# Layer with two half-step FFNs around an LRU and SSD mixer

A Trainium2 kernel in raw Bass, and a series of changes to it. Each change is traced through the code, then its result is given.

The kernel runs three blocks in turn: `first_half_step`, `mixer` and `last_half_step`, with `end_of_block` clearing the semaphores between them. In each block the sync engine loads weight units, the Pool engine splits them into high and low parts, and the tensor engine multiplies them with the split activations into two PSUM bank sets. The scalar engine evaluates activation functions and issues some of the DMAs, while the vector engine does norms, residuals, convolutions and the scan. Activations sit in `x` and `o.xn`, with `o.tmp` as scratch, and the mixer passes tiles to the last block through the DRAM tensor `d.mixed`. Within a block, order between engines and DMAs comes from explicit semaphore counts, and `drain` orders dependent vector instructions.

## The inputs

The reference program's inputs, by name, type and shape:

~~~text
x_prompt: float32 [1, 1024, 1024]
x_sample: float32 [8, 1, 1024]
state_lru_conv: float32 [1, 8, 3, 1024]
state_lru_h: float32 [1, 8, 1024]
state_ssd_conv: float32 [1, 8, 3, 1536]
state_ssd_h: float32 [1, 8, 16, 64, 128]
ffn1_norm: float32 [1, 1024]
ffn1_w_gate: float32 [1, 1024, 2816]
ffn1_w_up: float32 [1, 1024, 2816]
ffn1_w_down: float32 [1, 2816, 1024]
mix_norm: float32 [1, 1024]
w_in: float32 [1, 1024, 4624]
lru_conv_w: float32 [1, 4, 1024]
lru_conv_b: float32 [1, 1024]
lru_gate_a_w: float32 [1, 16, 64, 64]
lru_gate_a_b: float32 [1, 1024]
lru_gate_x_w: float32 [1, 16, 64, 64]
lru_gate_x_b: float32 [1, 1024]
lru_lambda: float32 [1, 1024]
lru_out_norm: float32 [1, 1024]
ssd_conv_w: float32 [1, 4, 1536]
ssd_conv_b: float32 [1, 1536]
ssd_dt_bias: float32 [1, 16]
ssd_a_log: float32 [1, 16]
ssd_d: float32 [1, 16]
ssd_norm: float32 [1, 1024]
w_out: float32 [1, 2048, 1024]
ffn2_norm: float32 [1, 1024]
ffn2_w_gate: float32 [1, 1024, 2816]
ffn2_w_up: float32 [1, 1024, 2816]
ffn2_w_down: float32 [1, 2816, 1024]
final_norm: float32 [1024]
~~~

## The kernel

This version passes the check below. Parts that the changes do not touch are left out, as marked.

~~~python
from contextlib import ExitStack
import concourse.bass as bass
from concourse import mybir
F32 = mybir.dt.float32
F32R = mybir.dt.float32r
ALU = mybir.AluOpType
ACT = mybir.ActivationFunctionType
AX_X = mybir.AxisListType.X
P = 128
PROMPT, DEC = 1024, 8
T = PROMPT + DEC
CHUNKS = 3
CH = T // CHUNKS
DM, DFF = 1024, 2816
KT = DM // P
FT = DFF // P
HEADS, HD, GROUPS, NST = 16, 64, 2, 128
GH = HEADS // GROUPS
QC = 128
NCH = PROMPT // QC
XT = 12
TAPS = 4
HIST = TAPS - 1
EPS = 1e-6
LRU_C = 8.0
FFN_BLOCKS = [(0, 8), (8, 8), (16, 6)]
V_FFN1, V_MIX, V_FFN2, V_FINAL, V_LRU, V_SSD, V_D = (KT * n for n in range(7))
V_COLS = 7 * KT
PAR_TAP, PAR_BIAS, PAR_GA, PAR_GX, PAR_LAM, PAR_NEG = 0, 4, 5, 6, 7, 8
PARS = 9
CT = XT + KT
class Units:
    def __init__(self):
        self.n = 0
    def pair(self, i, s):
        return i * 2 + (self.n + s)
# ... lines 37 to 43 left out
def loop(eng, n, body):
    if n == 1:
        body(0)
    else:
        with eng.Fori(0, n) as i:
            body(i)
class Weights:
    def __init__(self, nc, ctx, o, tag):
        def sem(name):
            return o.semaphore(nc, f"{tag}_{name}")
        self.nc = nc
        self.raw = [ctx.enter_context(nc.sbuf_tensor(f"{tag}_w_raw{s}", [P, KT * P], F32)) for s in range(2)]
        self.hi = [ctx.enter_context(nc.sbuf_tensor(f"{tag}_w_hi{s}", [P, KT * P], F32R)) for s in range(2)]
        self.lo = [ctx.enter_context(nc.sbuf_tensor(f"{tag}_w_lo{s}", [P, KT * P], F32R)) for s in range(2)]
        self.landed = [sem(f"weights_landed{s}") for s in range(2)]
        self.split = sem("weights_split")
        self.used = sem("unit_products_done")
        self.turn, self.load_turn = sem("split_turn"), sem("load_turn")
# ... lines 62 to 67 left out
    def split_unit(self, pool, units, i, s, nk):
# ... lines 69 to 77 left out
        pool.tensor_tensor(self.lo[s][:, 0:n], self.raw[s][:, 0:n], self.hi[s][:, 0:n].bitcast(F32),
                           ALU.subtract).then_inc(self.split, 1)
    def products(self, pe, units, i, s, bank_set, x_hi, x_lo, nk, hooks=None, ready=None):
        u = units.pair(i, s)
        pe.wait_ge(self.split, u + 1)
        for k in range(nk):
# ... lines 84 to 88 left out
            for n, (w, x) in enumerate(((w_hi, x_hi), (w_hi, x_lo), (w_lo, x_hi))):
                for c in range(CHUNKS):
                    last = pe.matmul(bank_set[:, c, 0:CH], w, x[:, k, c * CH:(c + 1) * CH],
                                     start=(k == 0 and n == 0), stop=(k == nk - 1 and n == 2))
        last.then_inc(self.used, 1)
def whole(bank_set):
    return bank_set[:, 0:CHUNKS, 0:CH]
def cut(x):
    return x.rearrange("p (c t) -> p c t", c=CHUNKS)
class Norm:
    def __init__(self, nc, sem, tag, x, tmp, total, scale, ones, vecs, bank_set, eps):
        self.x, self.tmp, self.total, self.scale = x, tmp, total, scale
        self.ones, self.vecs, self.bank_set, self.eps = ones, vecs, bank_set, eps
        self.squared = sem(f"{tag}_squared")
        self.added = sem(f"{tag}_square_added")
        self.summed = sem(f"{tag}_squares_summed")
        self.rooted = sem(f"{tag}_root_taken")
        self.done = sem(f"{tag}_normed")
        self.stored = [sem(f"{tag}_stored{n}") for n in range(2)]
    def scalar(self, act):
        for k in range(KT):
            if k >= 2:
                act.wait_ge(self.added, k - 1)
            act.activation(self.tmp[k % 2][:], self.x[:, k, :], ACT.Square).then_inc(self.squared, 1)
        act.wait_ge(self.summed, 1)
        act.activation(cut(self.scale[:]), whole(self.bank_set), ACT.Sqrt, bias=self.eps[:, 0:1],
                       scale=1.0 / DM).then_inc(self.rooted, 1)
    def tensor(self, pe):
        pe.wait_ge(self.added, KT)
        for c in range(CHUNKS):
            last = pe.matmul(self.bank_set[:, c, 0:CH], self.ones[:], self.total[:, c * CH:(c + 1) * CH],
                             start=True, stop=True)
        last.then_inc(self.summed, 1)
    def vector(self, dve, gain, hi=None, lo=None):
        for k in range(KT):
            dve.wait_ge(self.squared, k + 1)
            if k == 0:
                dve.tensor_copy(self.total[:], self.tmp[0][:]).then_inc(self.added, 1)
            else:
                dve.drain()
                dve.tensor_tensor(self.total[:], self.total[:], self.tmp[k % 2][:], ALU.add).then_inc(self.added, 1)
        dve.wait_ge(self.rooted, 1)
        dve.reciprocal(self.scale[:], self.scale[:])
        for k in range(KT):
            dve.drain()
            normed = self.tmp[k % 2]
            if hi is None and k >= 2:
                dve.wait_ge(self.stored[k % 2], 16 * (k // 2))
            last = dve.scalar_tensor_tensor(normed[:], self.x[:, k, :], self.vecs[:, gain + k:gain + k + 1],
                                            self.scale[:], ALU.mult, ALU.mult)
            if hi is None:
                last.then_inc(self.done, 1)
            else:
                dve.drain()
                split_rows(dve, normed, hi[:, k, :], lo[:, k, :]).then_inc(self.done, 1)
def split_rows(dve, x, hi, lo):
    dve.tensor_copy(hi, x[:])
    dve.drain()
    return dve.tensor_tensor(lo, x[:], hi.bitcast(F32), ALU.subtract)
class Ffn:
    def __init__(self, sem, tag, weights, x, xn, h, tmp, sets):
        self.w, self.x, self.xn, self.h, self.tmp, self.sets = weights, x, xn, h, tmp, sets
        self.set_read = [sem(f"{tag}_bank_set_read{s}") for s in range(2)]
        self.hidden = sem(f"{tag}_hidden_split")
        self.hidden_made = 0
    def sync(self, sp, units, gate_up, down):
        for first, n in FFN_BLOCKS:
            def load_gate_up(i):
                for s in range(2):
                    self.w.load(sp, units, i, s, gate_up[(i + first) * 2 + s], KT)
            first_then_loop(sp, n, load_gate_up)
            units.n += 2 * n
            def load_down(i):
                for s in range(2):
                    self.w.load(sp, units, i, s, down[i * 2 + s, :, first * P:(first + n) * P], n)
            loop(sp, KT // 2, load_down)
            units.n += KT
    def pool(self, pool, units):
        for first, n in FFN_BLOCKS:
            for pairs, nk in ((n, KT), (KT // 2, n)):
                def split_pair(i):
                    for s in range(2):
                        self.w.split_unit(pool, units, i, s, nk)
                first_then_loop(pool, pairs, split_pair)
                units.n += 2 * pairs
    def wait_set(self, pe, units, i, s):
        v = units.pair_of_set(i)
        if not (isinstance(v, int) and v == 0):
            pe.wait_ge(self.set_read[s], v)
    def tensor(self, pe, units, normed):
        (x_hi, x_lo), (h_hi, h_lo) = self.xn, self.h
        hidden = 0
        for b, (first, n) in enumerate(FFN_BLOCKS):
            def gate_up(i):
                for s in range(2):
                    self.wait_set(pe, units, i, s)
                    ready = None
                    if b == 0 and isinstance(i, int) and s == 0:
                        def ready(k):
                            pe.wait_ge(normed, k + 1)
                    self.w.products(pe, units, i, s, self.sets[s], x_hi, x_lo, KT, ready=ready)
            first_then_loop(pe, n, gate_up)
            units.n += 2 * n
            hidden += n
            pe.wait_ge(self.hidden, hidden)
            def down(i):
                for s in range(2):
                    self.wait_set(pe, units, i, s)
# ... lines 197 to 199 left out
    def scalar(self, act, units):
        for first, n in FFN_BLOCKS:
            def gate(i):
                v = units.pair_of_set(i)
                act.wait_ge(self.w.used, units.pair(i, 0) + 1)
                if not (isinstance(v, int) and v == 0):
                    act.wait_ge(self.set_read[1], v)
                act.activation(cut(self.tmp[0][:]), whole(self.sets[0]), ACT.Silu).then_inc(self.set_read[0], 1)
            first_then_loop(act, n, gate)
            units.n += 2 * n + KT
    def vector(self, dve, units):
        (h_hi, h_lo) = self.h
        for first, n in FFN_BLOCKS:
            def hidden(i):
# ... lines 214 to 218 left out
                dve.drain()
                split_rows(dve, self.tmp[1], h_hi[:, i, :], h_lo[:, i, :]).then_inc(self.hidden, 1)
            first_then_loop(dve, n, hidden)
            units.n += 2 * n
            self.residual(dve, units, 0.5)
    def residual(self, dve, units, factor, between=None):
        def add(i):
            for s in range(2):
# ... lines 227 to 229 left out
                dve.scalar_tensor_tensor(tile, whole(self.sets[s]), factor, tile,
                                         ALU.mult, ALU.add).then_inc(self.set_read[s], 1)
                if between:
                    between(i, s)
        loop(dve, KT // 2, add)
        units.n += KT
def first_half_step(nc, o, xt, gate_up, down, x_kept):
    with ExitStack() as ctx:
        def sem(name):
            return o.semaphore(nc, name)
        x = ctx.enter_context(nc.sbuf_tensor("x1", [P, KT, T], F32))
        h = [ctx.enter_context(nc.sbuf_tensor(f"h1_{n}", [P, KT, T], F32R)) for n in ("hi", "lo")]
        sets = [ctx.enter_context(nc.psum_tensor(f"set1_{s}", [P, CHUNKS, 512], F32)) for s in range(2)]
        weights = Weights(nc, ctx, o, "a")
        norm1 = Norm(nc, sem, "ffn1", x, o.tmp, o.tmp[2], o.tmp[3], o.ones, o.vecs, sets[0], o.eps)
        norm2 = Norm(nc, sem, "mix", x, o.tmp, o.tmp[2], o.tmp[3], o.ones, o.vecs, sets[0], o.eps)
        ffn = Ffn(sem, "ffn1", weights, x, o.xn, h, o.tmp, sets)
        vecs_landed, x_landed, x_stored, consts = (sem(n) for n in ("vecs_landed", "x_landed", "x_stored", "consts_set"))
        x_tiles = [sem(f"x_tile_landed{k}") for k in range(KT)]
        downs = KT // 2 * len(FFN_BLOCKS)
        reads = sum(n for _, n in FFN_BLOCKS) + downs
        with nc.Block() as block:
            @block.sync
            def _(sp):
                sp.dma_start(o.vecs[:], o.vecs_dram).then_inc(vecs_landed, 16)
                for k in range(KT):
                    sp.dma_start(x[:, k, :], xt[:, k, :]).then_inc(x_tiles[k], 16)
                ffn.sync(sp, Units(), gate_up, down)
                for s in range(2):
                    sp.wait_ge(ffn.set_read[s], reads)
                sp.dma_start(x_kept, x[:]).then_inc(x_stored, 16)
                sp.wait_ge(x_stored, 16)
            @block.gpsimd
            def _(pool):
                pool.memset(o.ones[:], 1.0)
                pool.memset(o.eps[:], EPS).then_inc(consts, 1)
                ffn.pool(pool, Units())
            @block.scalar
            def _(act):
                act.wait_ge(consts, 1)
                for k in range(KT):
                    act.wait_ge(x_tiles[k], 16)
                norm1.scalar(act)
                ffn.scalar(act, Units())
                for s in range(2):
                    act.wait_ge(ffn.set_read[s], reads)
                norm2.scalar(act)
            @block.tensor
            def _(pe):
                pe.wait_ge(consts, 1)
                norm1.tensor(pe)
                pe.wait_ge(norm1.rooted, 1)
                ffn.tensor(pe, Units(), norm1.done)
                norm2.tensor(pe)
            @block.vector
            def _(dve):
                dve.wait_ge(vecs_landed, 16)
                norm1.vector(dve, V_FFN1, *o.xn)
                ffn.vector(dve, Units())
                norm2.vector(dve, V_MIX, *o.xn)
def softplus(dve, act, v, t, magnitude, exponent):
    if act is not None:
        act.wait_ge(magnitude, 1)
        act.activation(t[0], t[0], ACT.Exp, scale=-1.0).then_inc(exponent, 1)
        return None
    dve.scalar_tensor_tensor(t[0], v, -1.0, v, ALU.mult, ALU.max).then_inc(magnitude, 1)
# ... lines 296 to 314 left out
A_STATE, A_UPD = (4096, 5120), 6144
A_SLAB, A_XDD, A_E2, A_Y, A_HT, A_BTOK, A_CB = 0, 1536, 2048, 2560, 3072, 4096, 4352
A_SEL_CH, A_MASK, A_DL, A_CDEC = 4608, 6656, 6784, 6792
A_DECAY, A_GATE_A, A_GATE_X, A_SQ, A_H, A_GELU, A_SILU = (T * n for n in range(7))
A_GATES = 7 * T
ARENA = A_GATES + 4 * P
def mixer(nc, o, d):
    with ExitStack() as ctx:
        def sb(name, shape, dt=F32):
            return ctx.enter_context(nc.sbuf_tensor(name, shape, dt))
        def sem(name):
            return o.semaphore(nc, name)
        w = Weights(nc, ctx, o, "m")
        xbc = sb("xbc", [P, XT, T])
        raw = sb("conv_in", [P, HIST + T])
        acc = sb("conv_out", [P, T])
        pars = sb("pars", [P, CT, PARS])
        par = sb("par", [P, PARS])
        hist_sum = sb("hist_sum", [P, CT, DEC])
# ... lines 334 to 344 left out
        set0 = ctx.enter_context(nc.psum_tensor("mset0", [P, CHUNKS, 512], F32))
        set1 = ctx.enter_context(nc.psum_tensor("mset1", [P, CHUNKS, 512], F32))
        bank6 = ctx.enter_context(nc.psum_tensor("bank6", [P, 512], F32))
        bank7 = ctx.enter_context(nc.psum_tensor("bank7", [P, 512], F32))
# ... lines 349 to 420 left out
        STATE_COLS = DEC * NST
        with nc.Block() as block:
            @block.sync
            def _(sp):
                sp.dma_start(dt_w[:], d.w_dt).then_inc(dt_w_landed, 16)
                sp.dma_start(pars[:], d.pars).then_inc(pars_landed, 16)
                sp.dma_start(hist, d.hist).then_inc(hist_landed, 16)
                sp.dma_start(heads[:], d.heads).then_inc(heads_landed, 16)
                sp.dma_start(lru_h0[:], d.lru_h0).then_inc(h0_landed, 16)
                sp.dma_start(d.kept_out, d.hist[:, :, DEC:]).then_inc(outputs_stored, 16)
                units = Units()
                def load_pair(i):
                    for s in range(2):
                        w.load(sp, units, i, s, d.w_in[i * 2 + units.n + s], KT)
                first_then_loop(sp, A1, load_pair)
                units.n += 2 * A1
                def load_x(i):
                    for s in range(2):
                        w.load(sp, units, i, s, d.w_in[i * 2 + units.n + s], KT)
                        if isinstance(i, int):
                            sp.wait_ge(bc_done, 1)
                        else:
                            sp.wait_ge(state_stored[s], i * 16)
                            sp.sem_inc(w.load_turn, 1)
                            sp.wait_ge(dec_y, i * 2 + (s - 1))
                            sp.sem_inc(w.load_turn, 1)
                        sp.dma_start(state[s], d.state_in[i * 2 + s]).then_inc(state_landed[s], 16)
                first_then_loop(sp, A2, load_x)
                units.n += 2 * A2
                loop(sp, PA, load_pair)
                units.n += 2 * PA
                loop(sp, PB, load_pair)
                sp.wait_ge(mixed_ready, KT)
                sp.dma_start(d.tail_out, tail[:]).then_inc(outputs_stored, 16)
                sp.dma_start(d.lru_h_out, lru_h[:]).then_inc(outputs_stored, 16)
                sp.wait_ge(outputs_stored, 64)
            @block.gpsimd
            def _(pool):
                units = Units()
                pool.memset(ident[:], 0.0)
                pool.memset(arena[:, A_SEL:A_SEL + HEADS * P], 0.0)
                pool.memset(arena[:, A_SEL2:A_SEL2 + HEADS * HD], 0.0).then_inc(cleared, 1)
                pool.wait_ge(cleared, 1)
                pool.affine_select(out=ident[:], in_=ident[:], compare_op=ALU.not_equal, fill=1.0, base=0,
                                   pattern=[[-1, P]], channel_multiplier=1)
                pool.affine_select(out=sel, in_=sel, compare_op=ALU.not_equal, fill=1.0, base=0,
                                   pattern=[[-1, HEADS], [0, P]], channel_multiplier=1)
                pool.affine_select(out=sel2, in_=sel2, compare_op=ALU.not_equal, fill=1.0, base=0,
                                   pattern=[[-2, KT], [-1, 2], [0, HD]], channel_multiplier=1)
                pool.memset(raw[:, 0:HIST], 0.0).then_inc(ident_ready, 1)
                def split_pair(i):
                    for s in range(2):
                        w.split_unit(pool, units, i, s, KT)
                first_then_loop(pool, A1 + A2, split_pair)
                units.n += 2 * (A1 + A2)
                pool.wait_ge(dec_y, KT)
                for s in range(2):
                    pool.wait_ge(state_stored[s], 16 * (KT // 2))
                pool.memset(arena[:, A_SEL_CH:A_SEL_CH + HEADS * P], 0.0)
                pool.memset(ht, 0.0)
                pool.memset(mask, 1.0).then_inc(cleared, 1)
                pool.wait_ge(cleared, 2)
                pool.affine_select(out=selc, in_=selc, compare_op=ALU.not_equal, fill=1.0, base=0,
                                   pattern=[[-1, HEADS], [0, P]], channel_multiplier=1)
                pool.affine_select(out=mask, in_=mask, compare_op=ALU.is_ge, fill=0.0, base=0,
                                   pattern=[[1, QC]], channel_multiplier=-1).then_inc(chunk_consts, 1)
                def chunk(c):
                    for s in range(2):
                        w.split_unit(pool, units, c, s, KT)
                    pool.wait_ge(slab_ready, c + 1)
                    pool.sem_inc(pool_turn, 1)
                    if not isinstance(c, int):
                        pool.wait_ge(y_done, c * 2)
                        pool.sem_inc(pool_turn, 1)
                    gain = o.vecs[:, V_D:V_D + KT].unsqueeze(2).broadcast_to([P, KT, QC])
                    pool.tensor_tensor(dxs, slab[:, 4:XT, :], gain, ALU.mult).then_inc(dxs_ready, 1)
                first_then_loop(pool, PA, chunk)
                units.n += 2 * PA
                pool.wait_ge(y_done, 2 * NCH)
                pool.memset(raw[:, 0:HIST], 0.0).then_inc(chunk_consts, 1)
                loop(pool, PB, split_pair)
            @block.tensor
            def _(pe):
# ... lines 504 to 553 left out
                def chunk(c):
                    def turn_x():
                        pe.wait_ge(slab_ready, c + 1)
                        for t in range(KT):
                            last = pe.transpose(set1[:, t // 4, t % 4 * P:(t % 4 + 1) * P], slab[:, 4 + t, :], ident[:])
                        last.then_inc(x_turned, 1)
                    def turn_b():
                        for g in range(GROUPS):
                            pe.transpose(b5[:, g * P:(g + 1) * P], slab[:, g, :], ident[:])
                        for g in range(GROUPS):
                            last = pe.matmul(b5[:, (2 + g) * P:(3 + g) * P], slab[:, g, :], slab[:, 2 + g, :],
                                             start=True, stop=True)
                        last.then_inc(cb_products, 1)
                    def widen(g):
                        if g == 0:
# ... lines 569 to 572 left out
                        for h in range(GH):
                            last = pe.matmul(set1[:, h // 4, h % 4 * QC:(h % 4 + 1) * QC], selc[:, g * GH + h, :],
                                             cum_row[:, bass.ds(c * QC, QC)], start=True, stop=True)
                        last.then_inc(rows_wide, 1)
                    def outputs(g):
                        pe.wait_ge(lmat_ready, c * 2 + (g + 1))
# ... lines 579 to 584 left out
                        for t in range(GH // 2):
                            last = pe.matmul(bank7[:, t * QC:(t + 1) * QC],
                                             ht[:, g * GH + 2 * t:g * GH + 2 * t + 2, :].rearrange("p h c -> p (h c)"),
                                             slab[:, 2 + g, :], start=True, stop=True)
                        last.then_inc(y_products, 1)
                        pe.matmul(b5, btok[:, g, :], xdd.rearrange("p h c -> p (h c)"),
                                  start=True, stop=True).then_inc(state_products, 1)
# ... lines 592 to 606 left out
                def gate(i, s):
                    pe.wait_ge(convolved, i * 2 + (XT + s + 1))
                    pe.wait_ge(gates_landed, i * 16 + 16)
                    for c in range(CHUNKS):
# ... lines 611 to 613 left out
                        for n, bank in enumerate((bank6, bank7)):
                            last = pe.matmul(bank[:, 0:CH], gates[:, s, n, :], acc[:, c * CH:(c + 1) * CH],
                                             start=True, stop=True)
                        last.then_inc(gate_products, 1)
                def lru_pair(i):
                    for s in range(2):
                        if not isinstance(i, int):
                            pe.wait_ge(lru_read[s], i)
                        w.products(pe, units, i, s, sets[s], x_hi, x_lo, KT)
                        if s == 1:
# ... lines 624 to 628 left out
                for n in range(3):
                    if n == 0:
                        pe.wait_ge(square_added, KT)
                        pe.wait_ge(lru_read[0], PB)
                    else:
                        pe.wait_ge(roots, n)
                    for c in range(CHUNKS):
                        last = pe.matmul(set0[:, c, 0:CH], o.ones[:], tmp[2 + n][:, c * CH:(c + 1) * CH],
                                         start=True, stop=True)
                    last.then_inc(sums, 1)
            def copy_raw(act, units, i, s, q, read):
                act.wait_ge(w.used, units.pair(i, s) + 1)
                if not (isinstance(q, int) and q == 0):
                    act.wait_ge(convolved, q)
                act.activation(cut(raw[:, HIST:HIST + T]), whole(sets[s]), ACT.Copy).then_inc(read[s], 1)
            @block.scalar
            def _(act):
# ... lines 646 to 666 left out
                act.wait_ge(bc_turned, 1)
                act.activation(tmp[0][0:DEC, 0:4 * P], bank6[0:DEC, :], ACT.Copy).then_inc(bc_copied, 1)
                for b in range(DEC):
                    act.wait_ge(bc_wide, b + 1)
                    act.activation(bc_dec[:, b], (bank6, bank7)[b % 2][:].rearrange("p (a c) -> p a c", a=4),
                                   ACT.Copy).then_inc(bc_read, 1)
                act.wait_ge(bc_read, DEC)
                act.sem_inc(bc_done, 1)
# ... lines 675 to 711 left out
                act.wait_ge(state_done, 2 * NCH)
                act.dma_start(d.prompt_state, ht.rearrange("p h c -> p (h c)")).then_inc(outputs_stored, 16)
                act.wait_ge(outputs_stored, 32)
                for n in range(2):
                    act.wait_ge(scratch_stored[n], 16 * NCH)
                act.wait_ge(chunk_consts, 2)
                def lru_tile(i, s):
                    t = i * 2 + s
                    first = isinstance(t, int) and t == 0
                    copy_raw(act, units, i, s, i * 2 + (XT + s), lru_read)
                    if s == 0:
                        if not isinstance(i, int):
                            act.wait_ge(gate_products, i * (2 * CHUNKS))
                        act.dma_start(gates.rearrange("p s n c -> p (s n c)"), d.gates[i]).then_inc(gates_landed, 16)
                    if not first:
                        act.wait_ge(mixed_ready, t)
                        act.wait_ge(squared, i * 4 + 2 * s)
                        act.wait_ge(mixed_stored, i * 64 + 32 * s)
                    act.dma_start(gelu, d.gelu_y[i * 2 + s]).then_inc(mates_landed, 16)
                    act.dma_start(silu, d.silu_z[i * 2 + s]).then_inc(mates_landed, 16)
                    act.wait_ge(convolved, i * 2 + (XT + s + 1))
                    for c in range(CHUNKS):
                        act.wait_ge(gate_products, i * (2 * CHUNKS) + (s * CHUNKS + c + 1))
                        at = slice(c * CH, (c + 1) * CH)
                        act.activation(gate_a[:, at], bank6[:, 0:CH], ACT.Sigmoid, bias=par[:, PAR_GA:PAR_GA + 1])
                        act.activation(gate_x[:, at], bank7[:, 0:CH], ACT.Sigmoid,
                                       bias=par[:, PAR_GX:PAR_GX + 1]).then_inc(gate_read, 1)
                    act.drain()
                    act.activation(decay, gate_a, ACT.Exp, scale=par[:, PAR_LAM:PAR_LAM + 1])
                    act.drain()
                    act.activation(gate_a, gate_a, ACT.Tanh, scale=par[:, PAR_NEG:PAR_NEG + 1])
                    act.activation(sq, decay, ACT.Square).then_inc(decays_ready, 1)
                    act.wait_ge(power_ready, i * 2 + (s + 1))
                    act.activation(sq, sq, ACT.Sqrt).then_inc(root_ready, 1)
                    act.wait_ge(gated_ready, i * 2 + (s + 1))
                    act.dma_start(d.mixed[i * 2 + (KT + s)], silu).then_inc(mixed_stored, 16)
                    act.activation(tmp[1][:], silu, ACT.Square).then_inc(squared, 1)
                    act.wait_ge(mixed_ready, i * 2 + (s + 1))
                    act.dma_start(d.mixed[i * 2 + s], gelu).then_inc(mixed_stored, 16)
                    act.activation(tmp[0][:], gelu, ACT.Square).then_inc(squared, 1)
                for i in range(1):
                    for s in range(2):
                        lru_tile(0, s)
                with act.Fori(1, PB) as i:
                    for s in range(2):
                        lru_tile(i, s)
                for n in range(3):
                    act.wait_ge(sums, n + 1)
                    act.activation(cut(tmp[2 + n][:]), whole(set0), ACT.Sqrt, bias=o.eps[:, 0:1],
                                   scale=(1.0 / DM if n == 0 else 2.0 / DM)).then_inc(roots, 1)
                act.wait_ge(mixed_stored, 16 * 2 * KT)
            @block.vector
            def _(dve):
# ... lines 765 to 781 left out
                dve.wait_ge(dt_w_landed, 16)
                split_rows(dve, dt_w, dt_w_hi[:], dt_w_lo[:]).then_inc(dt_split, 1)
                dve.wait_ge(heads_landed, 16)
                dve.wait_ge(dt_products, 1)
                dve.tensor_scalar(cut(dt_row), set0[0:HEADS, 0:CHUNKS, 0:CH], heads[:, 0:1], None, ALU.add).then_inc(dt_read, 1)
                dve.drain()
                softplus(dve, None, dt_row, low, dt_abs, dt_exp)
# ... lines 789 to 797 left out
                def convolve(q, read, v):
# ... lines 799 to 804 left out
                    for k in range(HIST):
# ... lines 806 to 808 left out
                        if k == 0:
                            dve.tensor_tensor(acc[:, PROMPT:T], acc[:, PROMPT:T], hist_sum[:, q, :], ALU.add)
                    last.then_inc(convolved, 1)
                def xbc_tile(i, s):
                    q = i * 2 + (units.n + s)
# ... lines 814 to 857 left out
                def chunk(c):
# ... lines 859 to 871 left out
                    for g in range(GROUPS):
# ... lines 873 to 878 left out
                        dve.tensor_tensor(lmat, bcast, cum.unsqueeze(2).broadcast_to([P, GH, QC]), ALU.subtract)
                        dve.tensor_tensor(dl, bcast[:, :, QC - 1], cum, ALU.subtract).then_inc(rows_read, 1)
                        dve.drain()
                        dve.tensor_scalar(lmat, lmat, 0.0, None, ALU.min).then_inc(seg_ready, 1)
                        dve.wait_ge(exp_ready, c * 2 + (g + 1))
                        if not isinstance(c, int) or g:
# ... lines 885 to 906 left out
                for n in range(3):
                    dve.memset(tmp[2 + n][:], 0.0)
                def lru_tile(i, s, g):
                    t = i * 2 + s
                    dve.drain()
                    if not (isinstance(t, int) and t == 0):
                        dve.wait_ge(gate_products, i * (2 * CHUNKS) + s * CHUNKS)
                    convolve(i * 2 + (XT + s), lru_read[s], i + 1)
                    dve.wait_ge(mates_landed, i * 64 + (32 * s + 32))
                    dve.tensor_tensor(silu, silu, xbc[:, i * 2 + (4 + s), :], ALU.mult).then_inc(gated_ready, 1)
                    dve.wait_ge(gate_read, i * (2 * CHUNKS) + (s + 1) * CHUNKS)
                    dve.tensor_tensor(gate_x, gate_x, acc[:], ALU.mult)
                    dve.wait_ge(decays_ready, i * 2 + (s + 1))
                    dve.scalar_tensor_tensor(sq, sq, 1.0, gate_a, ALU.add, ALU.mult).then_inc(power_ready, 1)
                    dve.wait_ge(squared, i * 4 + (2 * s + 1))
                    dve.tensor_tensor(tmp[3 + g][:], tmp[3 + g][:], tmp[1][:], ALU.add)
                    dve.drain()
                    dve.wait_ge(root_ready, i * 2 + (s + 1))
                    dve.tensor_tensor(gate_x, gate_x, sq, ALU.mult)
                    dve.tensor_tensor(hbuf[:, PROMPT:T], decay[:, PROMPT:T], lru_h0[:, t, :], ALU.mult)
                    dve.drain()
                    dve.tensor_tensor(hbuf[:, PROMPT:T], hbuf[:, PROMPT:T], gate_x[:, PROMPT:T], ALU.add)
                    dve.tensor_tensor_scan(hbuf[:, 0:PROMPT], decay[:, 0:PROMPT], gate_x[:, 0:PROMPT], 0.0, ALU.mult, ALU.add)
                    dve.drain()
                    dve.tensor_copy(lru_h[:, t, :], hbuf[:, PROMPT - 1:T])
                    dve.tensor_tensor(gelu, gelu, hbuf, ALU.mult).then_inc(mixed_ready, 1)
                    dve.drain()
                    dve.wait_ge(squared, i * 4 + (2 * s + 2))
                    dve.tensor_tensor(tmp[2][:], tmp[2][:], tmp[0][:], ALU.add).then_inc(square_added, 1)
                for s in range(2):
# ... lines 937 to 943 left out
                for n in range(3):
                    dve.wait_ge(roots, n + 1)
                    dve.reciprocal(tmp[2 + n][:], tmp[2 + n][:])
def last_half_step(nc, o, d, gate_up, down):
    with ExitStack() as ctx:
        def sem(name):
            return o.semaphore(nc, name)
        x = ctx.enter_context(nc.sbuf_tensor("x3", [P, KT, T], F32))
        h = [ctx.enter_context(nc.sbuf_tensor(f"h3_{n}", [P, KT, T], F32R)) for n in ("hi", "lo")]
        sets = [ctx.enter_context(nc.psum_tensor(f"set3_{s}", [P, CHUNKS, 512], F32)) for s in range(2)]
        weights = Weights(nc, ctx, o, "c")
        norm2 = Norm(nc, sem, "ffn2", x, o.tmp, o.tmp[2], o.tmp[3], o.ones, o.vecs, sets[0], o.eps)
        last_norm = Norm(nc, sem, "final", x, o.tmp, o.tmp[2], o.tmp[3], o.ones, o.vecs, sets[0], o.eps)
        ffn = Ffn(sem, "ffn2", weights, x, o.xn, h, o.tmp, sets)
        ssd_landed = [sem(f"ssd_tile_landed{k}") for k in range(KT)]
        lru_landed = [sem(f"lru_tile_landed{n}") for n in range(2)]
        x_landed = [sem(f"x3_tile_landed{k}") for k in range(KT)]
        ssd_split, lru_split = sem("ssd_tile_split"), sem("lru_tile_split")
        projections = KT
        reads = projections + sum(n for _, n in FFN_BLOCKS) + KT // 2 * len(FFN_BLOCKS)
        with nc.Block() as block:
            @block.sync
            def _(sp):
                units = Units()
                for k in range(KT):
                    sp.dma_start(x[:, k, :], d.mixed[KT + k]).then_inc(ssd_landed[k], 16)
                for half in (1, 0):
                    def load(i):
                        for s in range(2):
                            weights.load(sp, units, i, s, d.w_out[i * 2 + s, :, half * KT * P:(half + 1) * KT * P], KT)
                    first_then_loop(sp, KT // 2, load)
                    units.n += KT
                ffn.sync(sp, units, gate_up, down)
                for k in range(KT):
                    sp.wait_ge(last_norm.done, k + 1)
                    sp.dma_start(d.y_out[:, k, :], o.tmp[k % 2][:]).then_inc(last_norm.stored[k % 2], 16)
                for n in range(2):
                    sp.wait_ge(last_norm.stored[n], 16 * KT // 2)
            @block.gpsimd
            def _(pool):
                units = Units()
                for half in range(2):
                    def split_pair(i):
                        for s in range(2):
                            weights.split_unit(pool, units, i, s, KT)
                    first_then_loop(pool, KT // 2, split_pair)
                    units.n += KT
                ffn.pool(pool, units)
            @block.scalar
            def _(act):
                for k in range(2):
                    act.wait_ge(ssd_split, 6 + k + 1)
                    act.dma_start(o.tmp[k][:], d.mixed[k]).then_inc(lru_landed[k], 16)
                for k in range(KT):
                    act.wait_ge(ssd_landed[k], 16)
                    act.dma_start(x[:, k, :], d.x_kept[:, k, :]).then_inc(x_landed[k], 16)
                for k in range(2, KT):
                    act.wait_ge(lru_split, k - 1)
                    act.dma_start(o.tmp[k % 2][:], d.mixed[k]).then_inc(lru_landed[k % 2], 16)
                units = Units()
                units.n += 2 * KT
                for s in range(2):
                    act.wait_ge(ffn.set_read[s], projections)
                norm2.scalar(act)
                ffn.scalar(act, units)
                for s in range(2):
                    act.wait_ge(ffn.set_read[s], reads)
                last_norm.scalar(act)
            @block.tensor
            def _(pe):
                units = Units()
                x_hi, x_lo = o.xn
                for half in (1, 0):
                    hi, lo = o.xn if half else h
                    def project(i):
                        for s in range(2):
                            ffn.wait_set(pe, units, i, s)
                            ready = None
                            if half and isinstance(i, int) and s == 0:
                                def ready(k):
                                    pe.wait_ge(ssd_split, k + 1)
                            weights.products(pe, units, i, s, sets[s], hi, lo, KT, ready=ready)
                    if not half:
                        pe.wait_ge(lru_split, KT)
                    first_then_loop(pe, KT // 2, project)
                    units.n += KT
                norm2.tensor(pe)
                pe.wait_ge(norm2.rooted, 1)
                ffn.tensor(pe, units, norm2.done)
                last_norm.tensor(pe)
            @block.vector
            def _(dve):
                units = Units()
                for k in range(KT):
                    dve.drain()
                    dve.wait_ge(ssd_landed[k], 16)
                    dve.scalar_tensor_tensor(o.tmp[k % 2][:], x[:, k, :], o.vecs[:, V_SSD + k:V_SSD + k + 1],
                                             o.tmp[3 + k // 4][:], ALU.mult, ALU.mult)
                    dve.drain()
                    split_rows(dve, o.tmp[k % 2], o.xn[0][:, k, :], o.xn[1][:, k, :]).then_inc(ssd_split, 1)
                for k in range(KT):
                    dve.wait_ge(weights.used, k + 1)
                    dve.wait_ge(x_landed[k], 16)
                    tile = cut(x[:, k, :])
                    dve.scalar_tensor_tensor(tile, whole(sets[k % 2]), 1.0, tile, ALU.mult, ALU.add).then_inc(ffn.set_read[k % 2], 1)
                    lru = o.tmp[k % 2]
                    dve.wait_ge(lru_landed[k % 2], 16 * (k // 2 + 1))
                    dve.scalar_tensor_tensor(lru[:], lru[:], o.vecs[:, V_LRU + k:V_LRU + k + 1], o.tmp[2][:], ALU.mult, ALU.mult)
                    dve.drain()
                    split_rows(dve, lru, h[0][:, k, :], h[1][:, k, :]).then_inc(lru_split, 1)
                units.n += KT
                ffn.residual(dve, units, 1.0)
                norm2.vector(dve, V_FFN2, *o.xn)
                ffn.vector(dve, units)
                last_norm.vector(dve, V_FINAL)
class Names:
    pass
def build(nc, ins, outs):
# ... lines 1062 to 1066 left out
    d.x_kept = nc.dram_tensor("x_kept", [P, KT, T], F32, kind="Internal").ap()
    d.silu_z = nc.dram_tensor("silu_z", [KT, P, T], F32, kind="Internal").ap()
    d.gelu_y = nc.dram_tensor("gelu_y", [KT, P, T], F32, kind="Internal").ap()
    d.mixed = nc.dram_tensor("mixed", [2 * KT, P, T], F32, kind="Internal").ap()
    with ExitStack() as ctx:
        def sb(name, shape, dt=F32):
            return ctx.enter_context(nc.sbuf_tensor(name, shape, dt))
        o = Names()
        o.semaphores = []
        def semaphore(nc, name):
            o.semaphores.append(nc.alloc_semaphore(name=name))
            return o.semaphores[-1]
        o.semaphore = semaphore
        def end_of_block():
            nc.all_engine_barrier()
            nc.clear_and_free_semaphores(o.semaphores)
            nc.all_engine_barrier()
            o.semaphores = []
        o.vecs_dram = vecs
        o.vecs, o.ones, o.eps = sb("vecs", [P, V_COLS]), sb("ones", [P, P]), sb("eps", [P, 1])
        o.xn = [sb(f"xn_{n}", [P, KT, T], F32R) for n in ("hi", "lo")]
        o.tmp = [sb(f"tmp{n}", [P, T]) for n in range(5)]
        first_half_step(nc, o, xt, gate_up1, down1, d.x_kept)
        end_of_block()
        mixer(nc, o, d)
        end_of_block()
        last_half_step(nc, o, d, gate_up2, down2)
def kernel(x_prompt, x_sample, state_lru_conv, state_lru_h, state_ssd_conv, state_ssd_h,
           ffn1_norm, ffn1_w_gate, ffn1_w_up, ffn1_w_down, mix_norm, w_in,
           lru_conv_w, lru_conv_b, lru_gate_a_w, lru_gate_a_b, lru_gate_x_w, lru_gate_x_b,
           lru_lambda, lru_out_norm, ssd_conv_w, ssd_conv_b, ssd_dt_bias, ssd_a_log, ssd_d,
           ssd_norm, w_out, ffn2_norm, ffn2_w_gate, ffn2_w_up, ffn2_w_down, final_norm):
# ... lines 1099 to 1101 left out
    def features(v):
        v = np.asarray(v)
        v = v.reshape(v.shape[:-1] + (v.shape[-1] // P, P))
        return np.moveaxis(np.moveaxis(v, -1, 0), -1, 1)
    def tiles(w, order=None):
        w = np.asarray(w)
        k, m = w.shape[0] // P, w.shape[1] // P
# ... lines 1109 to 1111 left out
        return w.reshape(-1, P, k * P)
    def gate_up(gate, up):
        return np.stack([tiles(gate), tiles(up)], 1).reshape(2 * FT, P, DM)
    x = np.concatenate([np.asarray(x_prompt)[0], np.asarray(x_sample)[:, 0]])
# ... lines 1116 to 1161 left out
    in_aps = [nc.dram_tensor(n, a.shape, mybir.dt.from_np(a.dtype), kind="ExternalInput").ap() for n, a in ins.items()]
    out_aps = [nc.dram_tensor(f"out_{n}", s, F32, kind="ExternalOutput").ap() for n, s in outs.items()]
# ... lines 1164 to 1188 left out
~~~

## The check

Each version is built for the chip and then run in the instruction-level simulator with its race detector on. The run must end, and the outputs must be finite and agree with the reference within bounds. A version can fail by a data race (a PSUM bank conflict among them), a semaphore race, a deadlock, NaN or inf, wrong values, a read of memory that it has not written, or a refusal by the build. The simulator fills memory that was never written with NaN and refuses most reads of bytes that still belong to an earlier tile.

## Change 1, to the kernel above

~~~diff
--- before.py
+++ after.py
@@ -995,7 +995,6 @@
                     act.wait_ge(ssd_split, 6 + k + 1)
                     act.dma_start(o.tmp[k][:], d.mixed[k]).then_inc(lru_landed[k], 16)
                 for k in range(KT):
-                    act.wait_ge(ssd_landed[k], 16)
                     act.dma_start(x[:, k, :], d.x_kept[:, k, :]).then_inc(x_landed[k], 16)
                 for k in range(2, KT):
                     act.wait_ge(lru_split, k - 1)
~~~

The change removes the scalar engine's wait on `ssd_landed[k]` ahead of each DMA from `d.x_kept` into `x[:, k, :]` in `last_half_step`. Two things are to be checked: whether each `d.mixed[KT + k]` load into `x[:, k, :]` has landed before that DMA is issued, and whether the vector engine's scaled read of `x[:, k, :]` into `o.tmp` has finished before that DMA overwrites the tile.

On the vector engine, tile `k` runs `dve.wait_ge(ssd_landed[k], 16)`, then the `scalar_tensor_tensor` that reads `x[:, k, :]`, then `split_rows`, whose last instruction carries `.then_inc(ssd_split, 1)`. Each `ssd_landed[k]` belongs to one DMA, and the Trainium skill ("DMA: Bandwidth & Descriptors") states that the full 16 means all its data has landed. The loop takes its `KT` = 8 tiles in order, so `ssd_split` reaches 8 only after all eight loads have landed.

The scalar program's first loop waits `act.wait_ge(ssd_split, 6 + k + 1)` for `k` = 0 and 1, that is 7 and then 8. Both waits stand ahead of the first `d.x_kept` DMA, so every load into `x` has landed before any of those DMAs is issued.

For the read, a `dve.drain()` stands between the `scalar_tensor_tensor` and `split_rows`, and `split_rows` drains again before the subtract that increments. That increment fires when the subtract completes, so a count of 8 also closes all eight reads of `x`. The overwrites follow both the loads and the reads.

Verdict: it passes the check.

Result: the version passed the check.

## Change 2, to the kernel above

This one passes the check and is taken as given; a later change starts from it.

~~~diff
--- before.py
+++ after.py
@@ -103,9 +103,10 @@
         self.added = sem(f"{tag}_square_added")
         self.summed = sem(f"{tag}_squares_summed")
         self.rooted = sem(f"{tag}_root_taken")
+        self.scaled, self.high = sem(f"{tag}_scaled"), sem(f"{tag}_high_part")
         self.done = sem(f"{tag}_normed")
         self.stored = [sem(f"{tag}_stored{n}") for n in range(2)]
-    def scalar(self, act):
+    def scalar(self, act, hi=None):
         for k in range(KT):
             if k >= 2:
                 act.wait_ge(self.added, k - 1)
~~~

## Change 3, on top of change 1

~~~diff
--- before.py
+++ after.py
@@ -48,9 +48,9 @@
         with eng.Fori(0, n) as i:
             body(i)
 class Weights:
-    def __init__(self, nc, ctx, o, tag):
+    def __init__(self, nc, ctx, tag):
         def sem(name):
-            return o.semaphore(nc, f"{tag}_{name}")
+            return ctx.enter_context(nc.semaphore(f"{tag}_{name}"))
         self.nc = nc
         self.raw = [ctx.enter_context(nc.sbuf_tensor(f"{tag}_w_raw{s}", [P, KT * P], F32)) for s in range(2)]
         self.hi = [ctx.enter_context(nc.sbuf_tensor(f"{tag}_w_hi{s}", [P, KT * P], F32R)) for s in range(2)]
@@ -104,7 +104,7 @@
         self.summed = sem(f"{tag}_squares_summed")
         self.rooted = sem(f"{tag}_root_taken")
         self.done = sem(f"{tag}_normed")
-        self.stored = [sem(f"{tag}_stored{n}") for n in range(2)]
+        self.stored = sem(f"{tag}_stored")
     def scalar(self, act):
         for k in range(KT):
             if k >= 2:
@@ -133,7 +133,7 @@
             dve.drain()
             normed = self.tmp[k % 2]
             if hi is None and k >= 2:
-                dve.wait_ge(self.stored[k % 2], 16 * (k // 2))
+                dve.wait_ge(self.stored, 16 * (k - 1))
             last = dve.scalar_tensor_tensor(normed[:], self.x[:, k, :], self.vecs[:, gain + k:gain + k + 1],
                                             self.scale[:], ALU.mult, ALU.mult)
             if hi is None:
@@ -233,14 +233,15 @@
                     between(i, s)
         loop(dve, KT // 2, add)
         units.n += KT
-def first_half_step(nc, o, xt, gate_up, down, x_kept):
+def first_half_step(nc, outer, xt, gate_up, down, x_kept):
     with ExitStack() as ctx:
         def sem(name):
-            return o.semaphore(nc, name)
+            return ctx.enter_context(nc.semaphore(name))
         x = ctx.enter_context(nc.sbuf_tensor("x1", [P, KT, T], F32))
         h = [ctx.enter_context(nc.sbuf_tensor(f"h1_{n}", [P, KT, T], F32R)) for n in ("hi", "lo")]
         sets = [ctx.enter_context(nc.psum_tensor(f"set1_{s}", [P, CHUNKS, 512], F32)) for s in range(2)]
-        weights = Weights(nc, ctx, o, "a")
+        weights = Weights(nc, ctx, "a")
+        o = outer
         norm1 = Norm(nc, sem, "ffn1", x, o.tmp, o.tmp[2], o.tmp[3], o.ones, o.vecs, sets[0], o.eps)
         norm2 = Norm(nc, sem, "mix", x, o.tmp, o.tmp[2], o.tmp[3], o.ones, o.vecs, sets[0], o.eps)
         ffn = Ffn(sem, "ffn1", weights, x, o.xn, h, o.tmp, sets)
@@ -323,8 +324,8 @@
         def sb(name, shape, dt=F32):
             return ctx.enter_context(nc.sbuf_tensor(name, shape, dt))
         def sem(name):
-            return o.semaphore(nc, name)
-        w = Weights(nc, ctx, o, "m")
+            return ctx.enter_context(nc.semaphore(name))
+        w = Weights(nc, ctx, "m")
         xbc = sb("xbc", [P, XT, T])
         raw = sb("conv_in", [P, HIST + T])
         acc = sb("conv_out", [P, T])
@@ -725,7 +726,6 @@
                         act.dma_start(gates.rearrange("p s n c -> p (s n c)"), d.gates[i]).then_inc(gates_landed, 16)
                     if not first:
                         act.wait_ge(mixed_ready, t)
-                        act.wait_ge(squared, i * 4 + 2 * s)
                         act.wait_ge(mixed_stored, i * 64 + 32 * s)
                     act.dma_start(gelu, d.gelu_y[i * 2 + s]).then_inc(mates_landed, 16)
                     act.dma_start(silu, d.silu_z[i * 2 + s]).then_inc(mates_landed, 16)
@@ -947,11 +947,11 @@
 def last_half_step(nc, o, d, gate_up, down):
     with ExitStack() as ctx:
         def sem(name):
-            return o.semaphore(nc, name)
+            return ctx.enter_context(nc.semaphore(name))
         x = ctx.enter_context(nc.sbuf_tensor("x3", [P, KT, T], F32))
         h = [ctx.enter_context(nc.sbuf_tensor(f"h3_{n}", [P, KT, T], F32R)) for n in ("hi", "lo")]
         sets = [ctx.enter_context(nc.psum_tensor(f"set3_{s}", [P, CHUNKS, 512], F32)) for s in range(2)]
-        weights = Weights(nc, ctx, o, "c")
+        weights = Weights(nc, ctx, "c")
         norm2 = Norm(nc, sem, "ffn2", x, o.tmp, o.tmp[2], o.tmp[3], o.ones, o.vecs, sets[0], o.eps)
         last_norm = Norm(nc, sem, "final", x, o.tmp, o.tmp[2], o.tmp[3], o.ones, o.vecs, sets[0], o.eps)
         ffn = Ffn(sem, "ffn2", weights, x, o.xn, h, o.tmp, sets)
@@ -976,9 +976,8 @@
                 ffn.sync(sp, units, gate_up, down)
                 for k in range(KT):
                     sp.wait_ge(last_norm.done, k + 1)
-                    sp.dma_start(d.y_out[:, k, :], o.tmp[k % 2][:]).then_inc(last_norm.stored[k % 2], 16)
-                for n in range(2):
-                    sp.wait_ge(last_norm.stored[n], 16 * KT // 2)
+                    sp.dma_start(d.y_out[:, k, :], o.tmp[k % 2][:]).then_inc(last_norm.stored, 16)
+                sp.wait_ge(last_norm.stored, 16 * KT)
             @block.gpsimd
             def _(pool):
                 units = Units()
@@ -1071,24 +1070,12 @@
         def sb(name, shape, dt=F32):
             return ctx.enter_context(nc.sbuf_tensor(name, shape, dt))
         o = Names()
-        o.semaphores = []
-        def semaphore(nc, name):
-            o.semaphores.append(nc.alloc_semaphore(name=name))
-            return o.semaphores[-1]
-        o.semaphore = semaphore
-        def end_of_block():
-            nc.all_engine_barrier()
-            nc.clear_and_free_semaphores(o.semaphores)
-            nc.all_engine_barrier()
-            o.semaphores = []
         o.vecs_dram = vecs
         o.vecs, o.ones, o.eps = sb("vecs", [P, V_COLS]), sb("ones", [P, P]), sb("eps", [P, 1])
         o.xn = [sb(f"xn_{n}", [P, KT, T], F32R) for n in ("hi", "lo")]
         o.tmp = [sb(f"tmp{n}", [P, T]) for n in range(5)]
         first_half_step(nc, o, xt, gate_up1, down1, d.x_kept)
-        end_of_block()
         mixer(nc, o, d)
-        end_of_block()
         last_half_step(nc, o, d, gate_up2, down2)
 def kernel(x_prompt, x_sample, state_lru_conv, state_lru_h, state_ssd_conv, state_ssd_h,
            ffn1_norm, ffn1_w_gate, ffn1_w_up, ffn1_w_down, mix_norm, w_in,
~~~

The change scopes semaphores to each block's context, drops `end_of_block`, merges the two `stored` semaphores and removes a `squared` wait in the mixer's scalar `lru_tile`. Two things are to be checked: whether `stored` reaching `16 * (k - 1)` proves that the store reading `tmp[k % 2]` has completed, and whether the Square reading `gelu` has finished before the next tile's DMA overwrites `gelu`.

In `last_norm` the sync engine issues store `k` once `done` reaches `k + 1`, without waiting for store `k - 1`. Before it rewrites `tmp[0]` at `k` = 2, the vector engine waits for `stored` at 16, while stores 0 and 1 may both be in flight. The Trainium skill ("DMA: Bandwidth & Descriptors") says that early increments of the later DMA can fill such a count, so 16 does not prove store 0 complete. This is a fault, but the vector engine gets there only after the mixer's `lru_tile` waits on `mates_landed`.

In the scalar `lru_tile`, the first tile ends with `act.activation(tmp[0][:], gelu, ACT.Square)`, which raises `squared` to 2. The second tile (`i` = 0, `s` = 1) then loads `gelu` by DMA. Its waits are `w.used`, `convolved` at 13, `mixed_ready` at 1 and `mixed_stored` at 32. These come from matrix products, the convolution of the first LRU tile, the vector product and two stores; none comes from that Square.

The skill's PSUM page states that a sequencer waits for earlier instructions to be dispatched, not completed. The DMA can overwrite `gelu` while the Square reads it, which is a data race.

Verdict: it fails with a data race.

Result: the version failed with a data race.

~~~text
RaceCondition: Single-core race (core 0)
WRITE(arena) without proper synchronization with prior op READ(arena) which is Activation instruction #217, but this WRITE is only synchronized with Activation instructions through #215. The current op is SDMA packets on HWDGE queue of Activation (qActDynamicHW) engines 0,1,2,3,4,5,6,7,8,9,10,11,12,13,14,15 (#30 on engine 0).
Prior Instruction I-4410 : ACT Activation out=[dt.float32@tmp0_set:[[1032, 128], [1, 1032]]] in=[dt.float32@arena_set+5160:[[7736, 128], [1, 1032]], 0, 1, 0] func=ActivationFunctionType.Square  update:S[mixed_squared]++1
[cut]
~~~

## Change 4, on top of change 2

~~~diff
--- before.py
+++ after.py
@@ -114,6 +114,8 @@
         act.wait_ge(self.summed, 1)
         act.activation(cut(self.scale[:]), whole(self.bank_set), ACT.Sqrt, bias=self.eps[:, 0:1],
                        scale=1.0 / DM).then_inc(self.rooted, 1)
+        if hi is not None:
+            high_parts(act, self.tmp, hi, self.scaled, self.high)
     def tensor(self, pe):
         pe.wait_ge(self.added, KT)
         for c in range(CHUNKS):
@@ -132,16 +134,22 @@
         dve.reciprocal(self.scale[:], self.scale[:])
         for k in range(KT):
             dve.drain()
-            normed = self.tmp[k % 2]
             if hi is None and k >= 2:
                 dve.wait_ge(self.stored[k % 2], 16 * (k // 2))
-            last = dve.scalar_tensor_tensor(normed[:], self.x[:, k, :], self.vecs[:, gain + k:gain + k + 1],
-                                            self.scale[:], ALU.mult, ALU.mult)
-            if hi is None:
-                last.then_inc(self.done, 1)
-            else:
-                dve.drain()
-                split_rows(dve, normed, hi[:, k, :], lo[:, k, :]).then_inc(self.done, 1)
+            dve.scalar_tensor_tensor(self.tmp[k % 2][:], self.x[:, k, :], self.vecs[:, gain + k:gain + k + 1],
+                                     self.scale[:], ALU.mult, ALU.mult).then_inc(self.done if hi is None else self.scaled, 1)
+            if hi is not None and k:
+                low_part(dve, self.tmp, hi, lo, k - 1, self.high, self.done)
+        if hi is not None:
+            low_part(dve, self.tmp, hi, lo, KT - 1, self.high, self.done)
+def high_parts(act, tmp, hi, scaled, high):
+    for k in range(KT):
+        act.wait_ge(scaled, k + 1)
+        act.activation(hi[:, k, :], tmp[k % 2][:], ACT.Copy).then_inc(high, 1)
+def low_part(dve, tmp, hi, lo, k, high, done):
+    dve.drain()
+    dve.wait_ge(high, k + 1)
+    dve.tensor_tensor(lo[:, k, :], tmp[k % 2][:], hi[:, k, :].bitcast(F32), ALU.subtract).then_inc(done, 1)
 def split_rows(dve, x, hi, lo):
     dve.tensor_copy(hi, x[:])
     dve.drain()
@@ -270,11 +278,11 @@
                 act.wait_ge(consts, 1)
                 for k in range(KT):
                     act.wait_ge(x_tiles[k], 16)
-                norm1.scalar(act)
+                norm1.scalar(act, o.xn[0])
                 ffn.scalar(act, Units())
                 for s in range(2):
                     act.wait_ge(ffn.set_read[s], reads)
-                norm2.scalar(act)
+                norm2.scalar(act, o.xn[0])
             @block.tensor
             def _(pe):
                 pe.wait_ge(consts, 1)
@@ -716,10 +724,9 @@
                 for n in range(2):
                     act.wait_ge(scratch_stored[n], 16 * NCH)
                 act.wait_ge(chunk_consts, 2)
-                def lru_tile(i, s):
+                def lru_tile(i, s, last=False):
                     t = i * 2 + s
                     first = isinstance(t, int) and t == 0
-                    copy_raw(act, units, i, s, i * 2 + (XT + s), lru_read)
                     if s == 0:
                         if not isinstance(i, int):
                             act.wait_ge(gate_products, i * (2 * CHUNKS))
@@ -747,15 +754,20 @@
                     act.wait_ge(gated_ready, i * 2 + (s + 1))
                     act.dma_start(d.mixed[i * 2 + (KT + s)], silu).then_inc(mixed_stored, 16)
                     act.activation(tmp[1][:], silu, ACT.Square).then_inc(squared, 1)
+                    if not last:
+                        n, m = (i, 1) if s == 0 else (i + 1, 0)
+                        copy_raw(act, units, n, m, n * 2 + (XT + m), lru_read)
                     act.wait_ge(mixed_ready, i * 2 + (s + 1))
                     act.dma_start(d.mixed[i * 2 + s], gelu).then_inc(mixed_stored, 16)
                     act.activation(tmp[0][:], gelu, ACT.Square).then_inc(squared, 1)
-                for i in range(1):
-                    for s in range(2):
-                        lru_tile(0, s)
-                with act.Fori(1, PB) as i:
+                copy_raw(act, units, 0, 0, XT, lru_read)
+                for s in range(2):
+                    lru_tile(0, s)
+                with act.Fori(1, PB - 1) as i:
                     for s in range(2):
                         lru_tile(i, s)
+                for s in range(2):
+                    lru_tile(PB - 1, s, last=(s == 1))
                 for n in range(3):
                     act.wait_ge(sums, n + 1)
                     act.activation(cut(tmp[2 + n][:]), whole(set0), ACT.Sqrt, bias=o.eps[:, 0:1],
@@ -960,6 +972,7 @@
         lru_landed = [sem(f"lru_tile_landed{n}") for n in range(2)]
         x_landed = [sem(f"x3_tile_landed{k}") for k in range(KT)]
         ssd_split, lru_split = sem("ssd_tile_split"), sem("lru_tile_split")
+        ssd_scaled, ssd_high = sem("ssd_tile_scaled"), sem("ssd_tile_high_part")
         projections = KT
         reads = projections + sum(n for _, n in FFN_BLOCKS) + KT // 2 * len(FFN_BLOCKS)
         with nc.Block() as block:
@@ -992,6 +1005,7 @@
                 ffn.pool(pool, units)
             @block.scalar
             def _(act):
+                high_parts(act, o.tmp, o.xn[0], ssd_scaled, ssd_high)
                 for k in range(2):
                     act.wait_ge(ssd_split, 6 + k + 1)
                     act.dma_start(o.tmp[k][:], d.mixed[k]).then_inc(lru_landed[k], 16)
@@ -1005,7 +1019,7 @@
                 units.n += 2 * KT
                 for s in range(2):
                     act.wait_ge(ffn.set_read[s], projections)
-                norm2.scalar(act)
+                norm2.scalar(act, o.xn[0])
                 ffn.scalar(act, units)
                 for s in range(2):
                     act.wait_ge(ffn.set_read[s], reads)
@@ -1039,9 +1053,10 @@
                     dve.drain()
                     dve.wait_ge(ssd_landed[k], 16)
                     dve.scalar_tensor_tensor(o.tmp[k % 2][:], x[:, k, :], o.vecs[:, V_SSD + k:V_SSD + k + 1],
-                                             o.tmp[3 + k // 4][:], ALU.mult, ALU.mult)
-                    dve.drain()
-                    split_rows(dve, o.tmp[k % 2], o.xn[0][:, k, :], o.xn[1][:, k, :]).then_inc(ssd_split, 1)
+                                             o.tmp[3 + k // 4][:], ALU.mult, ALU.mult).then_inc(ssd_scaled, 1)
+                    if k:
+                        low_part(dve, o.tmp, *o.xn, k - 1, ssd_high, ssd_split)
+                low_part(dve, o.tmp, *o.xn, KT - 1, ssd_high, ssd_split)
                 for k in range(KT):
                     dve.wait_ge(weights.used, k + 1)
                     dve.wait_ge(x_landed[k], 16)
~~~

The change moves the high-part copies to the scalar engine through `high_parts`, delays `low_part` by one tile, and issues the mixer's next `copy_raw` before the `mixed_ready` wait. Two things are to be checked: whether `tmp[k % 2]` is rewritten only after `high_parts` and `low_part` have read it, and whether the earlier `copy_raw` can always get its `w.used` and `convolved` counts without later scalar work.

Vector iteration `k` writes `tmp[k % 2]`, whose previous tile is `k - 2`. Iteration `k - 1` ran `low_part` for that tile: it waited for `high` at `k - 1`, so the scalar copy had read the buffer, and the `dve.drain()` opening iteration `k` closes its own read. The last block repeats this with `ssd_scaled` and `ssd_high`. Its `high_parts` call opens the scalar program and supplies all 8 counts, and `ssd_split` at 7 and 8 covers both readers before the DMAs into `o.tmp`.

The moved `copy_raw` for tile `t + 1` needs `convolved` at 13 + `t`, the count already awaited in tile `t`. Its products need `lru_read[1]` at `i` or `lru_read[0]` at `i + 1`, both supplied by copies at least one tile old. The tile's own `gate_products` have also been awaited, so no later scalar work is needed.

In the peeled last pair `i` is an int, which skips `act.wait_ge(gate_products, i * (2 * CHUNKS))`. Tile `(PB - 2, 1)` had already awaited 6(`PB` - 2) + 6, the same count. One leading copy and `last` keep `PB` copies per bank set.

Verdict: it passes the check.

Result: the version passed the check.
